# A change to a kernel

A Trainium2 kernel in Tile. Each change is traced through the code before it is run; then its result is given, and at the end why.

## The inputs

From the reference program:

~~~python
D_MODEL = 2048
BATCH = 1
SEQ = 1024
DEPTH = 1
PLE_DIM = 256
ATTN_WIDTH = D_MODEL // 2
POOL_WIDTH = D_MODEL - ATTN_WIDTH
HEAD_DIM = 64
N_HEADS = ATTN_WIDTH // HEAD_DIM
N_KV_HEADS = max(1, N_HEADS // 8)
KV_GROUP = N_HEADS // N_KV_HEADS
WINDOW = 128
BLOCK = WINDOW
POOL_WINDOWS = (2, 4, 8, 16)
N_POOL_GROUPS = len(POOL_WINDOWS)
POOL_GROUP_DIM = POOL_WIDTH // N_POOL_GROUPS
REL_BUCKETS = 32
REL_MAX_DIST = 128
LN_EPS = 1e-5
DEEPNORM_ALPHA = (2.0 * DEPTH) ** 0.25
DEEPNORM_BETA = (8.0 * DEPTH) ** -0.25
Q_COLS = N_HEADS * HEAD_DIM
KV_COLS = N_KV_HEADS * HEAD_DIM
SPLIT_SIZES = (Q_COLS, KV_COLS, KV_COLS, ATTN_WIDTH, POOL_WIDTH, POOL_WIDTH)
SPLIT_POINTS = tuple(int(c) for c in np.cumsum(SPLIT_SIZES)[:-1])
IN_COLS = int(sum(SPLIT_SIZES))
kernel_name = "hymba_swa_sink_pool_deepnorm"
_drawn_inputs = setup_inputs
def setup_inputs(seed: int = 0) -> dict:
    key = jax.random.key(seed)
    ks = jax.random.split(key, 14)
    f32 = jnp.float32
    x = jax.random.normal(ks[0], (BATCH, SEQ, D_MODEL), f32)
    p = jax.random.normal(ks[1], (DEPTH, BATCH, SEQ, PLE_DIM), f32)
    w_in = jax.random.normal(ks[2], (DEPTH, D_MODEL, IN_COLS), f32) * D_MODEL ** -0.5
    b_in = jax.random.normal(ks[3], (DEPTH, IN_COLS), f32) * 0.02
    w_out = jax.random.normal(ks[4], (DEPTH, D_MODEL, D_MODEL), f32) * (D_MODEL ** -0.5 * DEEPNORM_BETA)
    attn_sinks = jax.random.normal(ks[5], (DEPTH, N_HEADS), f32) * 0.5
    rel_bias = jax.random.normal(ks[6], (REL_BUCKETS, N_HEADS), f32) * 0.1
    w_pool = jax.random.normal(ks[7], (DEPTH, N_POOL_GROUPS, POOL_GROUP_DIM, POOL_GROUP_DIM), f32) * POOL_GROUP_DIM ** -0.5
    pool_scale = 1.0 + 0.1 * jax.random.normal(ks[8], (DEPTH, POOL_WIDTH), f32)
    w_ple = jax.random.normal(ks[9], (DEPTH, PLE_DIM, D_MODEL), f32) * PLE_DIM ** -0.5
    w_gate_ple = jax.random.normal(ks[10], (DEPTH, D_MODEL, D_MODEL), f32) * D_MODEL ** -0.5
    ln_gain = 1.0 + 0.02 * jax.random.normal(ks[11], (DEPTH, D_MODEL), f32)
    ln_bias = 0.02 * jax.random.normal(ks[12], (DEPTH, D_MODEL), f32)
    return {"x": x, "p": p, "w_in": w_in, "b_in": b_in, "w_out": w_out,
            "attn_sinks": attn_sinks, "rel_bias": rel_bias, "w_pool": w_pool,
            "pool_scale": pool_scale, "w_ple": w_ple, "w_gate_ple": w_gate_ple,
            "ln_gain": ln_gain, "ln_bias": ln_bias}
def setup_inputs(seed=0):
    import zlib
    import numpy as np
    out = dict(_drawn_inputs(seed))
    spreads = {}
    factors = {'b_in': 8.0,
     'attn_sinks': 61.315,
     'rel_bias': 26.333,
     'pool_scale': 3.58,
     'ln_gain': 8.44,
     'ln_bias': 8.442}
    for name, (base, spread) in spreads.items():
        noise = np.random.default_rng([zlib.crc32(name.encode()), seed]).standard_normal(out[name].shape)
        drawn = base * np.exp(spread * noise) if base else spread * noise
        out[name] = __import__('jax').numpy.asarray(drawn.astype(out[name].dtype))
    for name, factor in factors.items():
        out[name] = (out[name] * factor).astype(out[name].dtype)
    return out
~~~

## The kernel

This version passes the check below. Parts that the changes do not touch are left out, as marked.

~~~python
from contextlib import ExitStack
import numpy as np
import concourse.bass as bass
import concourse.tile as tile
from concourse import mybir
from concourse.masks import make_identity
F32 = mybir.dt.float32
F32R = mybir.dt.float32r
AF = mybir.ActivationFunctionType
ALU = mybir.AluOpType
PSUM = bass.MemoryType.PSUM
DRAM = bass.MemoryType.DRAM
P = 128
T = 512
H = 4 * P
D = 2048
NB = 16
ALPHA = 2.0 ** 0.25
EPS = 1e-5
NEG = -1e30
Q0, KB, VB, GA0, U0, GP0 = 0, 8, 9, 10, 18, 26
C_BIN, C_PS, C_G, C_B, C_SINK, C_HEAD, C_N = 0, 34, 42, 58, 74, 138, 202
UNITS = {"p1": "b11", "p2": "b21", "p6": "t2", "p5": "t1", "p7": "t3", "p3": "b22", "p4": "t4"}
ALONE = ("p1", "p2", "p6", "p5", "p7", "p3", "p4")
BESIDE = ("p1", "p2", "p5", "p6", "p7", "p3", "p4")
PLAIN = ("a11", "a12", "a21", "a22")
BANKS = ("qa", "qb"), ("qa", "qb"), ("sc", "sc")
F1, F2 = 768, 256
class Job:
    def __init__(self, w, b0, b1, half, first, done, tokens=2 * T, plain=False):
        self.w, self.b, self.half, self.first, self.done = w, (b0, b1), half, first, done
        self.tokens, self.plain = tokens, plain
class Layer:
    def __init__(self, ctx, tc, x, p, win, wgate, wout, wple, wpool, cst, rel, out):
        self.tc, self.nc = tc, tc.nc
        self.x, self.p, self.wple, self.wpool, self.rel, self.out = x, p, wple, wpool, rel, out
        self.win, self.wgate, self.wout = win, wgate, wout
        self.ctx = ctx
        self.dram = self.pool("dram", 1, space=DRAM)
        self.ps = self.pool("ps", 1, space=PSUM)
        self.fix = self.pool("fix", 1)
        self.sm = self.pool("sm", 3)
        self.wp = self.pool("w", 4)
        self.rp = self.pool("r", 5)
        self.sp = self.pool("s1", 2)
        self.clock = 0
        self.slot_n = T + 16
        self.todo = {}
        self.n = 0
        self.cst = self.fix.tile([P, C_N], F32, name="cst")
        self.cst_src = cst
        self.groups, self.seq = [], []
        self.raw, self.unit, self.s1 = {}, {}, {}
        self.n_raw = self.n_split = self.n_used = 0
    def pool(self, n, b, ctx=None, **k):
        return (ctx or self.ctx).enter_context(self.tc.tile_pool(name=n, bufs=b, **k))
    def name(self, s):
        self.n += 1
        return f"{s}_{self.n}"
    def tile(self, pool, shape, tag, dt=F32, **k):
        return pool.tile(list(shape), dt, name=self.name(tag), tag=tag, **k)
    def slot(self, dt=F32):
        return self.tile(self.slots, [P, self.slot_n], "s", dt)
    def extra(self, dt=F32):
        return self.tile(self.extras, [P, T], "e", dt)
    def bank(self, tag, bufs, shape=(P, T)):
        return self.tile(self.ps, shape, tag, bufs=bufs)
    def scratch(self, s):
        n = self.name(s)
        return self.dram.tile([P, 2 * T], F32, name=n, tag=n)
    def c(self, i, n=1):
        return self.cst[:, i : i + n]
    def tt(self, out, a, b, op, eng=None):
        return (eng or self.nc.vector).tensor_tensor(out=out, in0=a, in1=b, op=op)
    def ident_act(self, out, a, bias=0.0, scale=1.0):
        self.nc.scalar.activation(out, a, AF.Identity, bias=bias, scale=scale)
    def lo(self, out, a, hi):
        self.tt(out, a, hi.bitcast(F32), ALU.subtract)
    def load(self, out, src):
        self.nc.sync.dma_start(out=out, in_=src)
        return out
    def fetch(self, src, extra=False):
        s = self.extra() if extra else self.slot()
        return self.load(s[:, : src.shape[-1]], src)
    def split(self, src, extra=False):
        n = src.shape[-1]
        hi, lo = ((self.extra if extra else self.slot)(F32R)[:, :n] for _ in range(2))
        self.nc.scalar.copy(out=hi, in_=src)
        self.lo(lo, src, hi)
        return hi, lo
    def after(self, n, fn):
        self.todo.setdefault(self.clock + n, []).append(fn)
    def tick(self):
        self.clock += 1
        for fn in self.todo.pop(self.clock, []):
            fn()
    def drain(self):
        while self.todo:
            self.tick()
    def mm3(self, ps, w, x, start, stop):
        (wh, wl), (xh, xl) = w, x
        mm = self.nc.tensor.matmul
        mm(ps, wh, xh, start=start, stop=False, skip_group_check=True)
        mm(ps, wh, xl, start=False, stop=False, skip_group_check=True)
        mm(ps, wl, xh, start=False, stop=stop, skip_group_check=True)
    def add(self, *jobs):
        order = PLAIN if jobs[0].plain else ALONE if len(jobs) == 1 else BESIDE
        self.groups.append((jobs, order))
        self.seq += [(j, o) for o in order for j in jobs]
    def load_raw(self, job):
        if id(job) not in self.raw:
            self.raw[id(job)] = [self.tile(self.rp, [P, 2 * H], "raw") for _ in range(2)]
            for i in range(2):
                self.load(self.raw[id(job)][i], job.w[job.b[i], job.half])
    def make_unit(self, i):
        job, o = self.seq[i]
        L, nc = self, self.nc
        self.load_raw(job)
        r0, r1 = self.raw[id(job)]
        a11, a12, a21, a22 = r0[:, :H], r0[:, H:], r1[:, :H], r1[:, H:]
        if o in ("p5", "p6") and id(job) not in self.s1:
            s1 = self.s1[id(job)] = self.tile(self.sp, [P, H], "s1")
            L.tt(s1, a21, a22, ALU.add)
            L.tt(a21, a11, a21, ALU.subtract)
            L.tt(a11, s1, a11, ALU.subtract)
            L.tt(a12, a12, a11, ALU.subtract)
        src = {"p1": a11, "p2": a12, "p5": self.s1.get(id(job)), "p6": a11, "p7": a21, "p3": a12, "p4": a22,
               "a11": a11, "a12": a12, "a21": a21, "a22": a22}[o]
        hi, lo = self.tile(self.wp, [P, H], "wh", F32R), self.tile(self.wp, [P, H], "wl", F32R)
# ... lines 130 to 132 left out
        if o in ("p4", "a22"):
            self.raw[id(job)] = None
    def units_to(self, n):
        while self.n_split < min(n, len(self.seq)):
            self.make_unit(self.n_split)
            self.n_split += 1
    def take(self):
        i = self.n_used
        self.n_used += 1
        self.units_to(i + 4)
        return self.unit.pop(i)
    def split_unit(self, u, src):
        hi, lo = (self.tile(self.xp, [P, 4, self.F], f"{u}{s}", F32R) for s in "hl")
        n = 4 // len(src)
        for i, r in enumerate(src):
            h, l = ((t[:, n * i : n * i + n] if n > 1 else t[:, i]) for t in (hi, lo))
            self.nc.scalar.copy(out=h, in_=r)
            self.lo(l, r, h)
        self.x_set[u] = (hi, lo)
    def two(self):
        return self.tile(self.twos, [P, 2, self.F], "two")
    def set_from(self, get, F, keep=None, first=None):
        r = {}
        def fetch(u):
            h, k = int(u[2]) - 1, 2 * (int(u[1]) - 1)
            r[u] = [self.load(self.two(), get(h, k + i)) for i in range(2)]
        def sub(u, a, b, place):
            out = []
            for k in range(2):
                o = r[place][k] if place else self.two()
                self.tt(o, r[a][k], r[b][k], ALU.subtract)
                if keep:
                    self.load(keep[u][k], o)
                out.append(o)
            r[u] = out
        split = lambda u: self.split_unit(u, r[u])
        def begin():
            self.F = F
            if first:
                first(fetch)
                return
            fetch("b11")
            fetch("b21")
        def s0():
            split("b11")
            if not first:
                fetch("b12")
        def s1():
            split("b21")
            sub("t1", "b12", "b11", "b11")
            if not first:
                fetch("b22")
        def s2():
            split("t1")
            sub("t2", "b22", "t1", None if keep else "t1")
        def s3():
            split("t2")
            sub("t3", "b22", "b12", "b12")
        def s4():
            split("t3")
            sub("t4", "b21", "t2", "b21")
        return [begin, s0, s1, s2, s3, s4, lambda: split("b22"), lambda: split("t4")]
    def set_kept(self, get, keep):
        r = {}
        def fetch(i):
            if i < 7:
                u = UNITS[BESIDE[i]]
                h, k = int(u[2:] or 1) - 1, 2 * (int(u[1]) - 1)
                r[u] = []
                for n in range(2):
                    src = keep[u][n] if u in keep else get(h, k + n)
                    r[u] += [self.fetch(src[:, m]) for m in range(2)]
        def step(i):
            u = UNITS[BESIDE[i]]
            self.split_unit(u, r.pop(u))
            fetch(i + 1)
        def begin():
            self.F = T
            fetch(0)
        return [begin] + [lambda i=i: step(i) for i in range(7)]
    def gather(self, dst, ps, first):
        if first:
            self.nc.scalar.copy(out=dst, in_=ps)
        else:
            self.tt(dst, dst, ps, ALU.add)
    def finished(self, job, i, t):
        if job.first is not None:
            self.nc.gpsimd.dma_start(out=t, in_=job.first(job.b[i]), accum_op=ALU.add)
        job.done(job.b[i], t)
    def run_group(self, g, steps=()):
        jobs, order = self.groups[g]
        ahead = [j for js, _ in self.groups[g + 1 : g + 2] for j in js]
        st = {}
        for i, job in enumerate(jobs):
            self.load_raw(job)
            st[job] = dict(tags=BANKS[i], out=[self.new_part(b) for b in job.b])
        for step in steps[:2]:
            step()
        for i, o in enumerate(order):
            for step in steps[i + 2 : i + 3]:
                step()
            for job in jobs:
                self.product(job, o, st[job])
                if i == 2 and job is jobs[-1]:
                    for j in ahead:
                        self.load_raw(j)
                self.tick()
    def product(self, job, o, s):
        c11, c12, c21, c22 = (t[:, h] for t in s["out"] for h in range(2))
        ta, tb = s["tags"]
        wh, wl = self.take()
        xh, xl = self.x_set[UNITS[o]]
        n = xh.shape[-1]
        if o in ("p1", "p2", "p5"):
            s[o] = self.bank(ta if o == "p1" else tb, 2)[:, :n]
        ps = s["p5" if o == "p3" else o if o in s else "p1"]
        for k in range(4):
            f = slice(k * P, (k + 1) * P)
            self.mm3(ps, (wh[:, f], wl[:, f]), (xh[:, k], xl[:, k]), k == 0 and o in s, k == 3)
        if o in ("p1", "p2"):
            self.gather(c11, ps, o == "p1")
        elif o == "p5":
            self.gather(c22, ps, True)
        elif o == "p6":
            self.gather(c12, ps, True)
        elif o == "p7":
            self.gather(c22, ps, False)
        elif o == "p3":
            self.gather(c12, ps, False)
        else:
            self.gather(c21, ps, True)
            for i, t in enumerate(s["out"]):
                self.finished(job, i, t)
    def run_plain(self, g):
        (job,), order = self.groups[g]
# ... lines 268 to 270 left out
        for i in range(2):
            ps = self.bank(BANKS[0][i], 2)[:, :F2]
            for u in range(2):
# ... lines 274 to 277 left out
                if u:
                    t = self.new_part(job.b[i])
                    self.nc.scalar.copy(out=t, in_=ps)
                    self.finished(job, i, t)
                self.tick()
    def k_build(self, g, src):
        nc = self.nc
        s, o = slice(64 * g, 64 * g + 64), slice(64 - 64 * g, 128 - 64 * g)
        for h in range(2):
            kf = src[h]
            self.ident_act(kf[s], kf[s], self.c(C_BIN + KB)[s])
            kh, kl = self.kk[h] = tuple(self.tile(self.kv, [P, T], f"k{i}{h}", F32R) for i in "hl")
            for d in (s, o):
                nc.scalar.copy(out=kh[d], in_=kf[s])
            for d in (s, o):
                self.lo(kl[d], kf[s], kh[s])
    def v_build(self, g, src):
        nc = self.nc
        def build(h):
            vf = src[h]
            ps = self.bank("tr", 1, (P, 4, 2, 64))
            for i in range(4):
                nc.tensor.transpose(ps[:, i].rearrange("p g d -> p (g d)"), vf[:, i * P : (i + 1) * P], self.ident)
            v = self.vv[h] = self.tile(self.kv, [P, 4, P], f"v{h}", F32R)
            nc.scalar.copy(out=v[:, :, 0:64], in_=ps[:, :, g])
            self.lo(v[:, :, 64:128], ps[:, :, g], v[:, :, 0:64])
        for h in range(2):
            self.ident_act(src[h], src[h], self.c(C_BIN + VB))
            self.after(2 + h, lambda h=h: build(h))
    def queries(self, j, c):
        self.ident_act(c, c, self.b8[:, j : j + 1], 0.125)
        self.load(self.qd[j], c.rearrange("p h t -> p (h t)"))
    def heads(self, h, j):
        nc, g = self.nc, j // 4
        st = self.tile(self.sm, [P, 64], "st")
        mx, neg, sk, den, rec = (st[:, 8 * i : 8 * i + 8] for i in range(5))
        qs, sc, pt, pv, pre, bias = [], {}, {}, {}, [], []
        def begin():
            rq = self.fetch(self.qd[j][:, h * T : h * T + T])
            bias.append(self.slot()[:, :T].rearrange("p (e k) -> p e k", e=2))
            self.load(bias[0], self.rel[j])
            qs.extend([self.slot(F32R), self.slot(F32R)])
            a, b = slice(0, 64), slice(64, 128)
            nc.scalar.copy(out=qs[0][a, :T], in_=rq[a, :T])
            self.lo(qs[0][b, :T], rq[a, :T], qs[0][a, :T])
            nc.scalar.copy(out=qs[1][b, :T], in_=rq[b, :T])
            self.lo(qs[1][a, :T], rq[b, :T], qs[1][b, :T])
        def k0(bq):
            return P if h == 0 and bq == 0 else 0
# ... lines 327 to 343 left out
        def shift(bq):
            f = slice(2 * bq, 2 * bq + 4)
            nc.vector.tensor_scalar(out=neg[:, f], in0=mx[:, f], scalar1=-1.0, scalar2=None, op0=ALU.mult)
            self.tt(sk[:, f], self.c(C_SINK + 8 * j + 2 * bq, 4), neg[:, f], ALU.add)
            nc.scalar.activation(sk[:, f], sk[:, f], AF.Exp)
        def softmax(bq):
            z, h2 = k0(bq), slice(2 * bq, 2 * bq + 2)
            for e in range(2):
                i = 2 * bq + e
                nc.scalar.activation(sc[bq][:, e, z:], sc[bq][:, e, z:], AF.Exp, bias=neg[:, i : i + 1],
                                     accum_out=den[:, i : i + 1])
            self.tt(den[:, h2], den[:, h2], sk[:, h2], ALU.add)
            nc.vector.reciprocal(out=rec[:, h2], in_=den[:, h2])
            old, cur = sc[bq][:, :, 0:P], sc[bq][:, :, P:]
            if z == 0:
                self.tt(cur, old, cur, ALU.add, nc.gpsimd)
            for e in range(2):
                i = 2 * bq + e
                nc.scalar.activation(cur[:, e], cur[:, e], AF.Copy, scale=rec[:, i : i + 1])
        def trans(bq):
# ... lines 364 to 371 left out
            for i, a in enumerate((hi, lo)):
                for side, o in enumerate((self.slot(F32R), a)):
                    o = o if side == 0 else a.bitcast(F32R)
                    a4, o4 = (t[:, :T].rearrange("p (c q) -> p c q", c=4) for t in (a, o))
                    sign = 1 if side else -1
                    nc.gpsimd.affine_select(out=o4, in_=a4, pattern=[[0, 4], [sign, P]], compare_op=ALU.is_ge, fill=0.0,
                                            base=0 if side else -1, channel_multiplier=-sign)
                    pt[bq // 2, side, i] = o
        def value(bq):
            if bq % 2 == 0:
# ... lines 382 to 390 left out
            if bq % 2 == 1:
                if not pre:
                    pre.append(self.slot())
                low = self.slot()
                low = low[0:64, :T].rearrange("p (b e q) -> p b e q", b=2, e=2)
                nc.scalar.copy(out=low, in_=ps[64:128])
                f = slice((bq - 1) * P, (bq + 1) * P)
                for e in range(2):
                    o = pre[0][64 * e : 64 * e + 64, f].rearrange("p (b q) -> p b q", b=2)
                    self.tt(o, ps[0:64, :, e], low[:, :, e], ALU.add)
            if bq == 3:
                self.load(self.pre[j][:, h * T : h * T + T], pre[0][:, :T])
        begin()
        for bq in range(4):
            t = 4 * (bq // 2)
            self.after(3 + 2 * bq, lambda bq=bq: score(bq))
            if bq % 2:
                self.after(7 + t, lambda bq=bq: shift(bq - 1))
                self.after(13 + t, lambda bq=bq: trans(bq - 1))
            self.after(8 + t, lambda bq=bq: softmax(bq))
            self.after(18 + t + bq % 2, lambda bq=bq: value(bq))
    def gate_attn(self, j, c):
        nc = self.nc
        nc.scalar.activation(c, c, AF.Silu, bias=self.c(C_BIN + GA0 + j))
        for h in range(2):
            f = slice(h * T, h * T + T)
            pre = self.fetch(self.pre[j][:, f])
            self.tt(pre, pre, c[:, h], ALU.mult, nc.gpsimd)
            self.load(self.cc[j // 2][:, j % 2, f], pre)
    def gate_pool(self, j, c):
        nc = self.nc
        nc.scalar.activation(c, c, AF.Silu, bias=self.c(C_BIN + GP0 + j))
        self.load(self.sgp[j], c.rearrange("p h t -> p (h t)"))
    def pool_u(self, j, c):
        nc, g = self.nc, j // 2
        w = 2 << g
        out = []
        for h in range(2):
            u = self.slot()
            if h == 0:
                nc.gpsimd.memset(u[:, 0:16], 0.0)
            else:
                self.ident_act(u[:, 0:16], c[:, 0, T - 16 :], self.c(C_BIN + U0 + j))
            self.ident_act(u[:, 16:], c[:, h], self.c(C_BIN + U0 + j))
            cur, d, first = u, 1, 1
            while d < w:
                nxt = self.slot()
                end = 2 * d == w
                f = 16 if end else first
                self.tt(nxt[:, f:], cur[:, f:], cur[:, f - d : T + 16 - d], ALU.add)
                cur, d = nxt, 2 * d
                first = first + d
            if h == 0:
                self.tt(cur[:, 16 : 16 + 16], cur[:, 16 : 16 + 16], self.c(C_HEAD + 16 * g, 16), ALU.mult, nc.gpsimd)
            nc.vector.scalar_tensor_tensor(out=cur[:, 16:], in0=cur[:, 16:], scalar=1.0 / w, in1=u[:, 16:],
                                           op0=ALU.mult, op1=ALU.subtract)
            out.append(self.split(cur[:, 16:], 2 * (j % 2) + h < 3))
        self.diff[j] = out
        if j % 2:
            self.after(7, lambda: self.mix(g))
    def mix(self, g):
        nc = self.nc
        f = slice((g % 2) * T, (g % 2) * T + T)
        wh, wl = (t.rearrange("p (k d) -> p k d", k=2) for t in self.split(self.fetch(self.wpool[g // 2][:, f])))
        for h in range(2):
            for e in range(2):
                ps = self.bank("sc", 2)
                for k in range(2):
                    s = slice(e * P, (e + 1) * P)
                    self.mm3(ps, (wh[:, k, s], wl[:, k, s]), self.diff[2 * g + k][h], k == 0, k == 1)
                j = 2 * g + e
                sg = self.fetch(self.sgp[j][:, h * T : h * T + T])
                nc.vector.scalar_tensor_tensor(out=sg, in0=ps, scalar=self.c(C_PS + j), in1=sg, op0=ALU.mult, op1=ALU.mult)
                self.load(self.cc[4 + j // 2][:, j % 2, h * T : h * T + T], sg)
    def embed_in(self):
        self.pp = {}
        for h in range(2):
            for k in range(2):
                r = self.fetch(self.p[h][:, k])
                hi, lo = ((self.extra if 4 * h + 2 * k + i < 6 else self.slot)(F32R)[:, :T] for i in range(2))
                self.nc.scalar.copy(out=hi, in_=r)
                self.lo(lo, r, hi)
                self.pp[h, k] = (hi, lo)
    def embed_w(self, i):
        if i < 8:
            f = slice((i % 2) * T, (i % 2) * T + T)
            self.we[i] = [t.rearrange("p (b k m) -> p b k m", b=2, k=2) for t in self.split(self.fetch(self.wple[i // 2][:, f]))]
    def embed(self, j, c):
        nc = self.nc
        nc.scalar.activation(c, c, AF.Sigmoid)
        def rest(h):
            ps = self.bank("sc", 2)
            for k in range(2):
                self.mm3(ps, tuple(t[:, j % 2, k] for t in self.we[j // 2]), self.pp[h, k], k == 0, k == 1)
            xx = self.fetch(self.xb(h, j))
            self.tt(c[:, h], c[:, h], ps, ALU.mult)
            nc.vector.scalar_tensor_tensor(out=c[:, h], in0=xx, scalar=ALPHA, in1=c[:, h], op0=ALU.mult, op1=ALU.add)
            if h:
                self.load(self.r[j], c.rearrange("p h t -> p (h t)"))
        for h in range(2):
            self.after(1 + 2 * (j % 2) + h, lambda h=h: rest(h))
        if j % 2:
            self.after(1, lambda: self.embed_w(j // 2 + 1))
    def xb(self, h, k):
        return self.x[h, k // 2][:, k % 2]
    def norm_begin(self, n, at, new):
        return dict(n=n, at=at, new=new, d={}, first=[], s=None,
                    cut=[(i, min(i + T, n)) for i in range(0, n, T)])
    def norm_add(self, L, j, d):
        L["d"][j] = d
        L["first"].append(d)
        k = len(L["first"])
        if k == 2:
            L["sum"] = L["new"]("sum")
            self.tt(L["sum"], L["first"][0], d, ALU.add)
        elif 2 < k <= 4:
            self.tt(L["sum"], L["sum"], d, ALU.add)
        if L["s"] is not None:
            self.tt(d, d, L["s"], ALU.subtract)
            self.tt(L["sum"], L["sum"], d, ALU.add)
            self.norm_square(L, d)
    def norm_sum(self, L, j, d):
        L["d"][j] = d
        k = len(L["d"])
        if k == 2:
            L["sum"] = L["new"]("sum")
            self.tt(L["sum"], L["first"][0], d, ALU.add)
        elif k > 2:
            self.tt(L["sum"], L["sum"], d, ALU.add)
        L["first"].append(d)
    def norm_centre(self, L):
        L["c"] = L["new"]("sh")
        self.norm_spread(L, L["c"], self.mean, L["sum"])
    def norm_deviation(self, L, j):
        d = L["d"][j]
        self.tt(d, d, L["c"], ALU.subtract)
        self.norm_square(L, d)
    def norm_square(self, L, d):
        if "sq" not in L:
            L["sq"] = L["new"]("sq")
            self.nc.scalar.activation(L["sq"], d, AF.Square)
            return
        q = L["new"]("q")
        self.nc.scalar.activation(q, d, AF.Square)
        self.tt(L["sq"], L["sq"], q, ALU.add, self.nc.gpsimd)
    def norm_spread(self, L, out, w, src):
        for i, e in L["cut"]:
            ps = self.bank("sc", 2)[:, : e - i]
            self.nc.tensor.matmul(ps, w, src[:, i:e], start=True, stop=True)
            self.nc.scalar.copy(out=out[:, i:e], in_=ps)
    def norm_shift(self, L):
        nc = self.nc
        m4 = L["new"]("m4")
# ... lines 544 to 553 left out
    def norm_mean(self, L):
        nc, n = self.nc, L["n"] // P
        ps = self.bank("pv", 1, (P, 16))
        st = self.tile(self.sm, [P, 64], "st")
        mom, msq, var, L["rstd"] = st[:, : 2 * n], st[:, 16 : 16 + n], st[:, 24 : 24 + n], st[:, 32 : 32 + n]
        parts = (L["sq"],) if "c" in L else (L["sq"], L["sum"])
# ... lines 560 to 572 left out
    def norm_scale(self, L):
        nc, n = self.nc, L["n"] // P
        dg = L["new"]("q")
        for b in range(n):
            f = slice(b * P, b * P + P)
            nc.scalar.activation(dg[:, f], self.ident, AF.Copy, scale=L["rstd"][:, b : b + 1])
        L["a"] = L["new"]("sum")
        self.norm_spread(L, L["a"], self.ones, dg)
    def norm_out(self, L, j, e1=None, e2=None):
        d = L["d"].pop(j)
        if "m" in L:
            self.tt(d, d, L["m"], ALU.subtract, e1)
        self.tt(d, d, L["a"], ALU.mult, e2)
        self.ident_act(d, d, self.c(C_B + j), self.c(C_G + j))
        for i, e in L["cut"]:
            h, f = divmod(L["at"] + i, T)
            self.load(self.out[h, j][:, f : f + e - i], d[:, i:e])
    def run(self):
        nc, tc, fix = self.nc, self.tc, self.fix
        warm = fix.tile([P, 256], F32R, name="warm")
# ... lines 593 to 598 left out
        self.qd = [self.scratch("q") for _ in range(8)]
        self.pre = [self.scratch("pre") for _ in range(8)]
        self.sgp = [self.scratch("sgp") for _ in range(8)]
        self.r = [self.scratch("r") for _ in range(NB)]
        kvd = {b: self.scratch("kv") for b in (KB, VB)}
        co = [self.scratch("co") for _ in range(NB)]
        self.cc = [self.dram.tile([P, 2, 2 * T], F32, name=f"cc{i}", tag=f"cc{i}") for i in range(8)]
        kept = {u: [self.dram.tile([P, 2, T], F32, name=f"{u}{k}", tag=f"{u}{k}") for k in range(2)] for u in ("t1", "t2", "t3", "t4")}
# ... lines 607 to 610 left out
        halves = lambda t: t.rearrange("p (h t) -> p h t", h=2)
        store = lambda w: hid if w is win else gat
        qkv = [(win, *p) for p in [(KB, VB)] + pairs(Q0, 4)]
        ga, gp, u = ([(win, *p) for p in pairs(b, 4)] for b in (GA0, GP0, U0))
        rest = gp + u + ga[:1] + [(wgate, *p) for p in pairs(0, 8)] + ga[1:]
        def keep(where):
            return lambda b, c: self.load(where[b], flat(c))
        def kept_part(where):
            return lambda b: halves(where[b])
        def finish(b, c):
            if b in (KB, VB):
                self.load(kvd[b], flat(c))
            else:
                self.queries(b - Q0, c)
        def consume(w):
            def done(b, c):
                if w is wgate:
                    self.embed(b, c)
                elif b >= GP0:
                    self.gate_pool(b - GP0, c)
                elif b >= U0:
                    self.pool_u(b - U0, c)
                else:
                    self.gate_attn(b - GA0, c)
            return done
        def jobs(todo, half, first, done, tokens=2 * T):
            return [Job(w, b0, b1, half, first(w), done(w), tokens) for w, b0, b1 in todo]
        s1 = jobs(qkv, 0, lambda w: None, lambda w: keep(hid))
        s2 = jobs(qkv, 1, lambda w: kept_part(hid), lambda w: finish)
        s2 += jobs(rest, 1, lambda w: None, lambda w: keep(store(w)))
        s3 = jobs(rest, 0, lambda w: kept_part(store(w)), consume)
        mixed = [(wout, *p) for p in pairs(0, 8)]
        s4 = jobs(mixed, 1, lambda w: kept_part(self.r), lambda w: keep(co))
        s5 = jobs(mixed, 0, lambda w: lambda b: co[b][:, :F1].rearrange("p (h t) -> p h t", h=2), lambda w: lambda b, c: self.norm_first(b, c), F1)
        s6 = [Job(w, b0, b1, 0, lambda b: co[b][:, F1:], lambda b, c: self.norm_second(b, c), F2, plain=True) for w, b0, b1 in mixed]
        self.add(*s1[:3])
        self.add(*s1[3:])
        for s in (s2, s3, s4, s5):
            self.add(*s[:2])
            for j in s[2:-2]:
                self.add(j)
            self.add(*s[-2:])
        for j in s6:
            self.add(j)
        n2, n3, n4, n5 = (len(s) - 2 for s in (s2, s3, s4, s5))
        most = ExitStack()
        self.xp = self.pool("x", 1, most, reuse_waits="tile")
        self.new_part = lambda b: self.tile(self.pp_, [P, 2, T], "part")
        work = ExitStack()
        self.pp_ = self.pool("p1", 6, work, reuse_waits="tile")
        r1 = self.pool("r1", 1, work, reuse_waits="tile")
        self.twos = self.pool("twos", 9, work, reuse_waits="tile")
        xs = [lambda h, k, k0=k0: self.x[h, k0 + k] for k0 in (0, 4)]
        for job in s1[:3]:
            self.raw[id(job)] = [self.tile(self.rp if job is not s1[2] or i else r1, [P, 2 * H], "raw") for i in range(2)]
        def piece(job, t, f):
            self.load(self.raw[id(job)][t][:, f], job.w[job.b[t], job.half][:, f])
        lo, up, all_ = slice(0, H), slice(H, 2 * H), slice(0, 2 * H)
        def first(fetch):
            piece(s1[0], 0, lo)
            fetch("b11")
            piece(s1[1], 0, lo)
            piece(s1[2], 0, lo)
            piece(s1[0], 0, up)
            fetch("b21")
            piece(s1[1], 0, up)
            piece(s1[2], 0, up)
            fetch("b12")
            for job in s1[:3]:
                piece(job, 1, all_)
            fetch("b22")
            self.load(self.cst, self.cst_src)
            self.units_to(4)
        self.run_group(0, self.set_from(xs[0], T, kept, first))
        self.ident = fix.tile([P, P], F32, name="ident")
        make_identity(nc, self.ident)
        self.ones4 = fix.tile([P, P], F32R, name="ones4")
        nc.gpsimd.memset(self.ones4.bitcast(F32), 1.0 / 512)
        self.ones = fix.tile([P, P], F32, name="ones")
        nc.gpsimd.memset(self.ones, 1.0)
        self.mean = fix.tile([P, P], F32, name="mean")
        nc.gpsimd.memset(self.mean, 1.0 / D)
        self.mhalf = fix.tile([P, 8], F32, name="mhalf")
        nc.gpsimd.memset(self.mhalf, -0.5)
        self.b8 = fix.tile([P, 8], F32, name="b8")
        nc.gpsimd.tensor_scalar(out=self.b8, in0=self.c(C_BIN, 8), scalar1=0.125, scalar2=1.0, op0=ALU.mult, op1=ALU.mult)
        self.run_group(1)
        g = 2
        self.run_group(g, self.set_from(xs[1], T))
        work.close()
        work, over = ExitStack(), ExitStack()
        self.pp_ = self.pool("p", 5, work, reuse_waits="tile")
        self.slots = self.pool("slots", 16, work, reuse_waits="tile")
        self.kv = self.pool("kv", 1, over, reuse_waits="tile")
        def build_kv(b, build, group):
            build(group, [self.fetch(kvd[b][:, h * T : h * T + T]) for h in range(2)])
        t = 8
        self.after(1, lambda: build_kv(KB, self.k_build, 0))
        self.after(2, lambda: build_kv(VB, self.v_build, 0))
        for i in range(16):
            self.after(t + 10 * i, lambda i=i: self.heads(i % 2, i // 2))
        self.after(t + 70 + 11, lambda: build_kv(KB, self.k_build, 1))
        self.after(t + 70 + 25, lambda: build_kv(VB, self.v_build, 1))
        for i in range(1, n2):
            self.run_group(g + i)
        g += n2
        for i in range(n3):
            if i == 3:
                over.close()
                over = ExitStack()
                self.extras = self.pool("e2", 6, over, reuse_waits="tile")
            if self.groups[g + i + 1][0][0].b[0] == 0 and i < n3 - 1:
                self.after(1, self.embed_in)
                self.after(2, lambda: self.embed_w(0))
            self.run_group(g + i, () if i else self.set_kept(xs[0], kept))
        g += n3
        self.drain()
        over.close()
        work.close()
        work = ExitStack()
        self.pp_ = self.pool("p2", 6, work, reuse_waits="tile")
        self.twos = self.pool("twos1", 9, work, reuse_waits="tile")
        pooled = self.set_from(lambda h, k: self.cc[4 + k][:, :, h * T : h * T + T], T)
        for i in range(n4):
            self.run_group(g + i, () if i else pooled)
        g += n4
        work.close()
        most.close()
        tail = ExitStack()
        half = F1 // 2
        pool = lambda n, b: self.pool(n, b, tail, reuse_waits="tile")
        self.xp, lns, de, dd, self.twos = pool("x1", 1), pool("ln", 1), pool("de", 8), pool("dd", 8), pool("twos2", 9)
        self.new_part = lambda b: self.tile(dd if b < 8 else de, [P, 2, F1 // 2], "d")
        one = self.norm_begin(F1, 0, lambda kind: self.tile(lns, [P, F1], "q" if kind == "m4" else kind, F32R if kind == "m4" else F32,
                                                                     bufs=2 if kind in ("q", "m4") else 1))
        self.norm_first = lambda b, c: self.norm_sum(one, b, flat(c))
        attended = self.set_from(lambda h, k: self.cc[k][:, :, h * half : h * half + half], half)
        for i in range(n5):
            self.run_group(g + i, () if i else attended)
        g += n5
        hi, lo = ([self.tile(self.xp, [P, 4, half], f"{u}{s}", F32R).rearrange("p k t -> p (k t)") for u in ("b11", "b21")] for s in "hl")
        self.F = half
        for k in range(4):
            r = self.load(self.two()[:, :, :F2], self.cc[k][:, :, F1:])
            f = slice((k % 2) * 2 * F2, (k % 2) * 2 * F2 + 2 * F2)
            h, l = (t[k // 2][:, f].rearrange("p (k t) -> p k t", k=2) for t in (hi, lo))
            nc.scalar.copy(out=h, in_=r)
            self.lo(l, r, h)
        self.x_plain = lambda k: tuple(t[k // 4][:, (k % 4) * F2 : (k % 4) * F2 + F2] for t in (hi, lo))
        rest_ = [self.tile(self.xp, [P, 4, half], u).rearrange("p k t -> p (k t)") for u in ("t1h", "t1l", "t2h", "t2l")]
        cell = lambda i: rest_[i // 6][:, (i % 6) * F2 : (i % 6) * F2 + F2]
        self.new_part = lambda b: cell(b)
        turn = {"sum": [16, 17], "sq": [18], "sh": [19, 20], "q": [21, 22]}
        def new(kind):
            if kind == "m4":
                return self.tile(self.twos, [P, 2, half], "two", F32R)[:, 0, :F2]
            turn[kind].append(turn[kind].pop(0))
            return cell(turn[kind][-1])
        two = self.norm_begin(F2, F1, new)
        self.norm_second = lambda b, c: self.norm_add(two, b, c)
        self.after(1, lambda: self.norm_centre(one))
        for j in range(NB):
            self.after(2 + j // 2, lambda j=j: self.norm_deviation(one, j))
        self.after(12, lambda: self.norm_mean(one))
        self.after(13, lambda: self.norm_scale(one))
        for j in range(NB):
            self.after(15 + j, lambda j=j: self.norm_out(one, j))
        for i in range(8):
            if i == 2:
                self.after(1, lambda: self.norm_shift(two))
            self.run_plain(g + i)
        self.drain()
        self.norm_mean(two)
        self.norm_scale(two)
        for j in range(NB):
            e = nc.gpsimd if j % 3 == 2 else None
            self.norm_out(two, j, e, e)
        tail.close()
def _bucket(d):
    large = 16 + (np.log(np.float32(max(d, 1)) / np.float32(16)) / np.float32(np.log(8.0)) * np.float32(16)).astype(np.int32)
    return d if d < 16 else min(int(large), 31)
def _blocks(w):
    return np.ascontiguousarray(w.reshape(2, 8, P, -1, P).transpose(3, 0, 2, 1, 4)).reshape(-1, 2, P, 1024)
def _layout(x, p, w_in, b_in, w_out, attn_sinks, rel_bias, w_pool, pool_scale, w_ple, w_gate_ple, ln_gain, ln_bias):
    a = {}
    a["x"] = x[0].reshape(2, T, 8, 2, P).transpose(0, 2, 4, 3, 1)
    a["p"] = p[0, 0].reshape(2, T, 2, P).transpose(0, 3, 2, 1)
    a["win"] = _blocks(w_in[0])
    a["wgate"] = _blocks(w_gate_ple[0])
    a["wout"] = _blocks(w_out[0])
    a["wple"] = w_ple[0].reshape(2, P, 4, 4, P).transpose(2, 1, 3, 0, 4).reshape(4, P, 1024)
# ... lines 802 to 815 left out
def build(nc, tc, a, out):
    with ExitStack() as ctx:
        Layer(ctx, tc, a["x"], a["p"], a["win"], a["wgate"], a["wout"], a["wple"], a["wpool"], a["cst"], a["rel"], out).run()
def kernel(**inputs):
    import concourse.bacc as _bacc
    from concourse.bass_utils import run_bass_kernel_spmd as _run
    arrays = _layout(**{k: np.asarray(v) for k, v in inputs.items()})
    nc = _bacc.Bacc("TRN2", target_bir_lowering=False, num_devices=1, dynamic_dma_scratch_size=1024)
    a = {k: nc.dram_tensor(f"in_{k}", v.shape, F32, kind="ExternalInput").ap() for k, v in arrays.items()}
    out = nc.dram_tensor("out_0", (2, NB, P, T), F32, kind="ExternalOutput").ap()
    with tile.TileContext(nc) as tc:
        build(nc, tc, a, out)
    r = _run(nc, [{f"in_{k}": v for k, v in arrays.items()}], core_ids=[0])
    o = r.results[0]["out_0"]
    return np.ascontiguousarray(o.transpose(0, 3, 1, 2)).reshape(1, 1024, D)
~~~

## The check

Each version is built for the chip and then run in the instruction-level simulator with its race detector on. The run must end, and the outputs must be finite and agree with the reference within bounds. A version can fail by a data race, a semaphore race, a deadlock, NaN or inf, wrong values, a read of memory that it has not written, or a refusal by the build. The simulator fills memory that was never written with NaN and refuses most reads of bytes that still belong to an earlier tile. Tile gives a tile its slot at its first write; tiles of one tag take their slots in the order in which the code first writes them, while other ready work may be reordered; a deadlock over slots is found when the kernel is built.

## Change 1, to the kernel above

~~~diff
--- before.py
+++ after.py
@@ -54,6 +54,8 @@
         self.n_raw = self.n_split = self.n_used = 0
     def pool(self, n, b, ctx=None, **k):
         return (ctx or self.ctx).enter_context(self.tc.tile_pool(name=n, bufs=b, **k))
+    def work_pool(self, n, b, ctx):
+        return self.pool(n, b, ctx, side="right", reuse_waits="tile")
     def name(self, s):
         self.n += 1
         return f"{s}_{self.n}"
@@ -171,17 +173,13 @@
             if first:
                 first(fetch)
                 return
-            fetch("b11")
-            fetch("b21")
+            for u in ("b11", "b21", "b12", "b22"):
+                fetch(u)
         def s0():
             split("b11")
-            if not first:
-                fetch("b12")
         def s1():
             split("b21")
             sub("t1", "b12", "b11", "b11")
-            if not first:
-                fetch("b22")
         def s2():
             split("t1")
             sub("t2", "b22", "t1", None if keep else "t1")
@@ -205,10 +203,11 @@
         def step(i):
             u = UNITS[BESIDE[i]]
             self.split_unit(u, r.pop(u))
-            fetch(i + 1)
+            fetch(i + 2)
         def begin():
             self.F = T
             fetch(0)
+            fetch(1)
         return [begin] + [lambda i=i: step(i) for i in range(7)]
     def gather(self, dst, ps, first):
         if first:
@@ -216,9 +215,11 @@
         else:
             self.tt(dst, dst, ps, ALU.add)
     def finished(self, job, i, t):
-        if job.first is not None:
-            self.nc.gpsimd.dma_start(out=t, in_=job.first(job.b[i]), accum_op=ALU.add)
-        job.done(job.b[i], t)
+        if job.first is None:
+            job.done(job.b[i], t)
+            return
+        self.nc.gpsimd.dma_start(out=t, in_=job.first(job.b[i]), accum_op=ALU.add)
+        self.after(3, lambda: job.done(job.b[i], t))
     def run_group(self, g, steps=()):
         jobs, order = self.groups[g]
         ahead = [j for js, _ in self.groups[g + 1 : g + 2] for j in js]
@@ -226,14 +227,14 @@
         for i, job in enumerate(jobs):
             self.load_raw(job)
             st[job] = dict(tags=BANKS[i], out=[self.new_part(b) for b in job.b])
-        for step in steps[:2]:
+        for step in steps[:1]:
             step()
         for i, o in enumerate(order):
-            for step in steps[i + 2 : i + 3]:
+            for step in steps[i + 1 : i + 2]:
                 step()
             for job in jobs:
                 self.product(job, o, st[job])
-                if i == 2 and job is jobs[-1]:
+                if i == (2 if len(jobs) + len(ahead) > 2 else 0) and job is jobs[-1]:
                     for j in ahead:
                         self.load_raw(j)
                 self.tick()
@@ -415,7 +416,7 @@
         for h in range(2):
             f = slice(h * T, h * T + T)
             pre = self.fetch(self.pre[j][:, f])
-            self.tt(pre, pre, c[:, h], ALU.mult, nc.gpsimd)
+            self.tt(pre, pre, c[:, h], ALU.mult)
             self.load(self.cc[j // 2][:, j % 2, f], pre)
     def gate_pool(self, j, c):
         nc = self.nc
@@ -447,7 +448,7 @@
             out.append(self.split(cur[:, 16:], 2 * (j % 2) + h < 3))
         self.diff[j] = out
         if j % 2:
-            self.after(7, lambda: self.mix(g))
+            self.after(9, lambda: self.mix(g))
     def mix(self, g):
         nc = self.nc
         f = slice((g % 2) * T, (g % 2) * T + T)
@@ -657,9 +658,9 @@
         self.xp = self.pool("x", 1, most, reuse_waits="tile")
         self.new_part = lambda b: self.tile(self.pp_, [P, 2, T], "part")
         work = ExitStack()
-        self.pp_ = self.pool("p1", 6, work, reuse_waits="tile")
-        r1 = self.pool("r1", 1, work, reuse_waits="tile")
-        self.twos = self.pool("twos", 9, work, reuse_waits="tile")
+        self.pp_ = self.work_pool("p1", 6, work)
+        r1 = self.work_pool("r1", 1, work)
+        self.twos = self.work_pool("twos", 9, work)
         xs = [lambda h, k, k0=k0: self.x[h, k0 + k] for k0 in (0, 4)]
         for job in s1[:3]:
             self.raw[id(job)] = [self.tile(self.rp if job is not s1[2] or i else r1, [P, 2 * H], "raw") for i in range(2)]
@@ -681,7 +682,9 @@
             fetch("b22")
             self.load(self.cst, self.cst_src)
             self.units_to(4)
-        self.run_group(0, self.set_from(xs[0], T, kept, first))
+        begin, *steps = self.set_from(xs[0], T, kept, first)
+        begin()
+        self.run_group(0, steps)
         self.ident = fix.tile([P, P], F32, name="ident")
         make_identity(nc, self.ident)
         self.ones4 = fix.tile([P, P], F32R, name="ones4")
@@ -694,59 +697,76 @@
         nc.gpsimd.memset(self.mhalf, -0.5)
         self.b8 = fix.tile([P, 8], F32, name="b8")
         nc.gpsimd.tensor_scalar(out=self.b8, in0=self.c(C_BIN, 8), scalar1=0.125, scalar2=1.0, op0=ALU.mult, op1=ALU.mult)
+        begin, *steps = self.set_from(xs[1], T)
+        begin()
         self.run_group(1)
         g = 2
-        self.run_group(g, self.set_from(xs[1], T))
+        self.run_group(g, steps)
         work.close()
-        work, over = ExitStack(), ExitStack()
-        self.pp_ = self.pool("p", 5, work, reuse_waits="tile")
-        self.slots = self.pool("slots", 16, work, reuse_waits="tile")
-        self.kv = self.pool("kv", 1, over, reuse_waits="tile")
+        parts, work, over = ExitStack(), ExitStack(), ExitStack()
+        self.pp_ = pp = self.work_pool("p", 5, parts)
+        self.slots = self.work_pool("slots", 16, work)
+        self.kv = self.work_pool("kv", 1, over)
         def build_kv(b, build, group):
             build(group, [self.fetch(kvd[b][:, h * T : h * T + T]) for h in range(2)])
         t = 8
         self.after(1, lambda: build_kv(KB, self.k_build, 0))
         self.after(2, lambda: build_kv(VB, self.v_build, 0))
         for i in range(16):
-            self.after(t + 10 * i, lambda i=i: self.heads(i % 2, i // 2))
-        self.after(t + 70 + 11, lambda: build_kv(KB, self.k_build, 1))
-        self.after(t + 70 + 25, lambda: build_kv(VB, self.v_build, 1))
+            self.after(t + 9 * i, lambda i=i: self.heads(i % 2, i // 2))
+        self.after(t + 63 + 10, lambda: build_kv(KB, self.k_build, 1))
+        self.after(t + 63 + 24, lambda: build_kv(VB, self.v_build, 1))
+        begin, *steps = self.set_kept(xs[0], kept)
         for i in range(1, n2):
+            if i == n2 - 1:
+                begin()
             self.run_group(g + i)
         g += n2
+        pooled, *make_pooled = self.set_from(lambda h, k: self.cc[4 + k][:, :, h * T : h * T + T], T)
         for i in range(n3):
             if i == 3:
                 over.close()
                 over = ExitStack()
-                self.extras = self.pool("e2", 6, over, reuse_waits="tile")
+                self.extras = self.work_pool("e2", 6, over)
             if self.groups[g + i + 1][0][0].b[0] == 0 and i < n3 - 1:
                 self.after(1, self.embed_in)
                 self.after(2, lambda: self.embed_w(0))
-            self.run_group(g + i, () if i else self.set_kept(xs[0], kept))
+            if i == n3 - 1:
+                over.close()
+                work.close()
+                work = ExitStack()
+                self.slots = self.work_pool("slots1", 4, work)
+                self.twos = self.work_pool("twos1", 9, work)
+                pooled()
+            self.run_group(g + i, () if i else steps)
         g += n3
-        self.drain()
-        over.close()
-        work.close()
-        work = ExitStack()
-        self.pp_ = self.pool("p2", 6, work, reuse_waits="tile")
-        self.twos = self.pool("twos1", 9, work, reuse_waits="tile")
-        pooled = self.set_from(lambda h, k: self.cc[4 + k][:, :, h * T : h * T + T], T)
+        half = F1 // 2
+        attended, *make_attended = self.set_from(lambda h, k: self.cc[k][:, :, h * half : h * half + half], half)
         for i in range(n4):
-            self.run_group(g + i, () if i else pooled)
+            if i == 1:
+                work.close()
+                work = ExitStack()
+                self.twos = self.work_pool("twos2", 8, work)
+                d0 = self.work_pool("d0", 5, work)
+            if i == n4 - 1:
+                attended()
+            self.run_group(g + i, () if i else make_pooled)
         g += n4
-        work.close()
         most.close()
         tail = ExitStack()
-        half = F1 // 2
         pool = lambda n, b: self.pool(n, b, tail, reuse_waits="tile")
-        self.xp, lns, de, dd, self.twos = pool("x1", 1), pool("ln", 1), pool("de", 8), pool("dd", 8), pool("twos2", 9)
-        self.new_part = lambda b: self.tile(dd if b < 8 else de, [P, 2, F1 // 2], "d")
-        one = self.norm_begin(F1, 0, lambda kind: self.tile(lns, [P, F1], "q" if kind == "m4" else kind, F32R if kind == "m4" else F32,
-                                                                     bufs=2 if kind in ("q", "m4") else 1))
+        self.xp, lns, d2 = pool("x1", 1), pool("ln", 1), pool("d2", 6)
+        def new_d(b):
+            if b < 5:
+                return self.tile(d0, [P, 2, half], "d")
+            if b >= 10:
+                return self.tile(d2, [P, 2, half], "d")
+            return self.tile(pp, [P, 2 * T], "part")[:, :F1].rearrange("p (h t) -> p h t", h=2)
+        self.new_part = new_d
+        one = self.norm_begin(F1, 0, lambda kind: self.tile(lns, [P, F1], kind, bufs=2 if kind == "q" else 1))
         self.norm_first = lambda b, c: self.norm_sum(one, b, flat(c))
-        attended = self.set_from(lambda h, k: self.cc[k][:, :, h * half : h * half + half], half)
         for i in range(n5):
-            self.run_group(g + i, () if i else attended)
+            self.run_group(g + i, () if i else make_attended)
         g += n5
         hi, lo = ([self.tile(self.xp, [P, 4, half], f"{u}{s}", F32R).rearrange("p k t -> p (k t)") for u in ("b11", "b21")] for s in "hl")
         self.F = half
@@ -786,6 +806,8 @@
             e = nc.gpsimd if j % 3 == 2 else None
             self.norm_out(two, j, e, e)
         tail.close()
+        work.close()
+        parts.close()
 def _bucket(d):
     large = 16 + (np.log(np.float32(max(d, 1)) / np.float32(16)) / np.float32(np.log(8.0)) * np.float32(16)).astype(np.int32)
     return d if d < 16 else min(int(large), 31)
~~~

### Trace

1. The diff in order:
   - `work_pool`: pools with `side="right"`.
   - `set_from` and `set_kept`: fetches move earlier; tags `two` and `s`.
   - `finished`: for jobs with `first`, `job.done` moves to `after(3)`.
   - `run_group`: one step runs before the loop instead of two, and raw prefetch timing changes.
   - `gate_attn`: the multiply moves to VectorE.
   - `pool_u`: `mix` moves from 7 to 9 ticks later.
   - `run`: pools are reopened on the right, the head spacing goes from 10 to 9, and `begin` calls are hoisted. Pools `slots1`, `twos1`, `twos2`, `d0`, `d2` serve later phases. `new_d` draws from three pools, and the closes move.

2. Pool nesting. On the right, `p` opens first, then `slots`, then `kv` or `e2`. At `i == n3 - 1`, `over` closes, then `work`, then `slots1` and `twos1` open. At `i == 1` of the next loop, `work` closes and `twos2` and `d0` open. `most` closes the last left pool, `x`. The closes are last-in first-out on each side.

3. Space, in the two tightest phases.
   - Tail: `x1` 14 × 6144 = 86016; `ln` 5 × 3072 = 15360; `d2` 18432; `p` 20480; `twos2` 24576; `d0` 15360. Sum 180224.
   - Always open: `w` 16384, `raw` 20480, `s1` 4096, together 40960. Visible `fix` and `sm` tiles come to about 4736. Total near 225920.
   - Heads phase: 114688 + 20480 + 33792 + 12288 = 181248, as before; with 45696, about 226944.
   - The Trainium skill's SBUF page gives 224 KiB active per partition, 229376 bytes, less descriptor scratch; the kernel asks for a scratch of 1024. Both phases fit what is visible, so no refusal shows here.

4. Deferred `done` against `kvd`. Let group 2 end at clock C. Its job 0 finishes at C−2, so its stores fire at C+1. `build_kv(KB)` is registered later for the same tick, so it stands behind them in the list. VB is fetched at C+2. Queries 0 and 1 are stored at C+2 and read from C+8 on. The stores precede the fetches.

5. Head spacing 9. Head 7 starts at t+63, with its last score at t+72; the new K build is at t+73, and head 8 first scores at t+75. Head 7's last value is at t+86; V builds land at t+89 and t+90. Head 8 has h=0 and takes its first value at t+90, after the h=0 build. The order matches the earlier version. Slot pressure in `score`, `trans` and `value` depends on lines left out, so no count is concluded there.

6. `gate_attn` on VectorE: `pre` and `c` are both SBUF tiles spanning all partitions from 0, so the operands are legal.

7. `extras` under the new delays. The pool has 6 slots of tag `e`, opened at `i == 3`. The list is `rest = gp + u + ga[:1] + [wgate...] + ga[1:]`, 4+4+1+8+3 = 20 jobs. Group i holds `s3[i+1]` for the single jobs, so u0..u3 are groups 3..6, ga0 is group 7, and gate 0 is group 8. Each u job calls `pool_u` for two j. The flag `2 * (j % 2) + h < 3` is true three times, so 3 × 2 = 6 extras per job. `embed_in` takes 6 more through `4 * h + 2 * k + i < 6`.

8. Middle trip, u0 then u1. If u0's last product runs at clock c, `pool_u` is at c+3 and `mix` at c+12. u1's `pool_u` is at c+10, before `mix(0)`. Question: do u1's extras block `mix(0)`? They wait for `mix(0)` to read the old six. `mix(0)` needs `s` slots written after those of u1's `pool_u`. With extras blocked, the held `s` tiles are three `cur`, u1's fourth hi/lo pair and u0's fourth pair: 7 of 16. `mix(0)` needs no later extra, and ready work may move ahead. This pair therefore clears.

9. Last trip, u3 in group 6, last product at clock c.
   - Before the change, `pool_u` for j = 6, 7 ran at c, taking the extras of `diff` 6 and 7. `embed_in` was registered in group 7 (start clock c+1) by `after(1)`, thus c+2. `mix(3)` ran at c+7. The tag order was `diff` then `pp`, and `mix(3)` released `diff` for `pp`.
   - After it, `pool_u` for j = 6, 7 runs at c+3, while `if self.groups[g + i + 1][0][0].b[0] == 0` still fires at i = 7 and `embed_in` still runs at c+2. The code now writes six `pp` extras before the six of `diff` 6 and 7.

10. Question: are the `pp` extras released before `diff` 6/7 needs them? Their readers are in `embed`: `self.mm3(ps, ..., self.pp[h, k], ...)`, for every j from 0 to 15. u2's extras go free through `mix(2)` at c+5, and all six slots pass to `pp`. The split for `pool_u(6)` then needs an `e` slot, and each of the six is held until the last embed that reads it, near the end of the gate jobs. So `pool_u(6)` cannot write its hi tile first.

11. Question: can all the embeds run while `diff` 6/7 waits?
    - `mix(3)` is called at c+12 and opens `ps = self.bank("sc", 2)`, whose first write is a matmul reading `self.diff[2 * g + k][h]`, that is `diff[6]` (then `diff[7]`). It cannot be written yet.
    - Gate 0 finishes at c+14, `embed(0)` runs at c+17, and `rest` at c+18 opens `ps = self.bank("sc", 2)`, the same tag.
    - Tiles of one tag are first written in code order, so embed's bank waits behind `mix(3)`'s banks.
    - The cycle is: `diff[6]` extra waits for `pp` release; `pp` waits for embed matmuls; embed's `sc` bank waits for `mix(3)`'s bank; that matmul waits for `diff[6]`.
    Reordering of other ready work does not help, since every edge is a data dependency or a slot in tag order. No later close frees the slots: `over.close()` at `i == n3 - 1` is itself after the embeds' reads.

12. Remaining places. `d0`, `pp` and `d2` give parts 0–4, 5–9 and 10–15 their own slots: 5, 5 and 6. `pooled()` at the last group of s3 loads `cc[4..7]`, written by the `mix` calls earlier in code. Neither adds an earlier failure.

13. Weighing. The visible space and the nesting hold, and the reordered DRAM traffic stays store before load. The one fault is the swap of `embed_in` and the last `pool_u`, which gives a closed wait over the six `e` slots and the `sc` banks. It follows from call order alone, so it holds on any schedule and should be found at build as a slot deadlock.

Verdict before the run: it deadlocks (chance of passing: 5 in 100).

### Result

The version deadlocked.

~~~text
DeadlockException: Deadlock detected!
Tile s_1657_8391 (needed by I-8393, InstTensorTensor from kernel.py::76) is waiting for a slot of tag 's' of pool 'slots' (bufs=16); all of that tag's slots are held by s_1572_8068, s_1573_8069, s_1604_8239, s_1607_8245, s_1610_8251, s_1614_8259, s_1615_8260, s_1623_8290, s_1630_8307, s_1637_8323, s_1645_8343, s_1646_8344, s_1648_8349, s_1649_8350, s_1655_8388, s_1656_8390.
Tile sc_1662_8416 (needed by I-8417, InstMatmult from kernel.py::105) is waiting for a slot of tag 'sc' of pool 'ps' (bufs=2); all of that tag's slots are held by sc_1658_8394, sc_1660_8405.
Tile e_1606_8242 (needed by I-8244, InstTensorTensor from kernel.py::76) is waiting for a slot of tag 'e' of pool 'e2' (bufs=6); all of that tag's slots are held by e_1554_8025, e_1560_8039, e_1561_8040, e_1566_8054, e_1567_8055, e_1605_8241.
Tile raw_1782_9098 (needed by I-9100, InstDMACopy from kernel.py::82) is waiting for a slot of tag 'raw' of pool 'r' (bufs=5); all of that tag's slots are held by raw_1715_8719, raw_1716_8720, raw_1748_8908, raw_1749_8909, raw_1781_9097.
Tile part_1711_8700 (needed by I-8794, InstTensorCopy from kernel.py::214) is waiting for a slot of tag 'part' of pool 'p' (bufs=5); all of that tag's slots are held by part_1597_8215, part_1598_8216, part_1673_8496, part_1674_8497, part_1710_8699.
Tile wh_1750_8912 (needed by I-8914, InstTensorCopy from kernel.py::132) is waiting for a slot of tag 'wh' of pool 'w' (bufs=4); all of that tag's slots are held by wh_1720_8743, wh_1727_8777, wh_1741_8869, wh_1745_8890.
Tile qb_1762_8970 (needed by I-8971, InstMatmult from kernel.py::105) is waiting for a slot of tag 'qb' of pool 'ps' (bufs=2); all of that tag's slots are held by qb_1729_8781, qb_1752_8916.
If the tiles on a line above must be live at the same time, raise bufs= for their tag or give some of them another tag.
  line 848, in kernel: with tile.TileContext(nc) as tc:
~~~

## Trying a fix

The early `embed_in`, with `embed_w(0)` behind it, is the source, but the message closes one `mix` earlier than step 11. `s_1657` is the low half of `mix(2)`'s weights. `embed_in` ran before `mix(2)`: `e_1606` waits for u2's extras `e_1554` to `e_1567`. All 16 `s` slots are held: 2 of `diff[5]`, 3 fetches of `p`, 2 of `pp`, 3 sums and 2 halves of u3, 2 of `embed_w(0)`, 2 of `mix(2)`. The repair must put `embed_in` after `mix(3)` (c+12) and before the first `rest` (c+18); its own `after` calls decide that. Deferred `done` slips likewise past two fixed delays: `norm_centre(one)` precedes the last `norm_sum`, two ticks after group end against three, and `norm_shift(two)` precedes the fourth `norm_add`. Both need `after(2)`.

~~~diff
--- before.py
+++ after.py
@@ -730,6 +730,6 @@
                 self.extras = self.work_pool("e2", 6, over)
             if self.groups[g + i + 1][0][0].b[0] == 0 and i < n3 - 1:
-                self.after(1, self.embed_in)
-                self.after(2, lambda: self.embed_w(0))
+                self.after(12, self.embed_in)
+                self.after(13, lambda: self.embed_w(0))
             if i == n3 - 1:
                 over.close()
@@ -789,5 +789,5 @@
         two = self.norm_begin(F2, F1, new)
         self.norm_second = lambda b, c: self.norm_add(two, b, c)
-        self.after(1, lambda: self.norm_centre(one))
+        self.after(2, lambda: self.norm_centre(one))
         for j in range(NB):
             self.after(2 + j // 2, lambda j=j: self.norm_deviation(one, j))
@@ -798,5 +798,5 @@
         for i in range(8):
             if i == 2:
-                self.after(1, lambda: self.norm_shift(two))
+                self.after(2, lambda: self.norm_shift(two))
             self.run_plain(g + i)
         self.drain()
~~~

`embed_in` moves to c+13 and `embed_w(0)` to c+14, so both `mix` calls come first. At `mix(2)` seven `s` slots are held; three for weights and four for `sg` make 14 of 16. `diff` extras free before `pp` asks. Each norm call lands in the tick of the last deferred `done` and was registered after it. No space is added. The risk is a later fault in the four-slot `slots1`, the tail pools or a left-out line that the deadlock hid. Chance of passing: 80 in 100.

The patched version passed the check.

The run confirms that the build no longer deadlocks and that the check passes; the patched version was not run on a chip. The first hunk cures the fault. "The repair must put `embed_in` after `mix(3)`" is too strong: the `e` order asks only that it follow `pool_u` at c+3, and a place after `mix(2)` at c+5 also keeps its fetches and halves out of the `s` count at that `mix`. The "two ticks after group end against three" count from the last product; from the clock at which the group has ended they are one and two. Neither `norm` hunk was tested alone, so neither is proven.

## Why change 1 failed

Tiles of one tag get their slots in the order in which the code first writes them, so a call that asks for a scarce tag may come before the call that releases it only if the releasing call can still run: its tiles must not stand behind tiles that wait for that release, and enough slots of every other tag must be left for it. In the passing version `pool_u` at c+3 still precedes `mix(2)` at c+5, with seven `s` slots held. In change 1 `embed_in` at c+2 and `embed_w(0)` at c+3 add seven more, and `mix(2)` finds two free slots where its weights need three. Before the change, `pool_u` ran at once and `mix` seven ticks later: `mix(2)` was called at c and `embed_in` at c+2.

By the printed clocks, a fixed delay that consumes a deferred `done` has to be as late as that `done`. No run shown here isolates this second rule.

On a chip. The build stops while the instructions are being ordered, so no program exists and nothing reaches a chip.

The trace in hindsight. The forecast was right. Steps 9 to 11 reached the early `embed_in`, but placed the lock too late. Step 10: "u2's extras go free through `mix(2)` at c+5, and all six slots pass to `pp`" is false: `mix(2)` itself stalls, and five of u2's extras are still held. Step 13's "The one fault is the swap of `embed_in` and the last `pool_u`" misses `embed_in` ahead of `mix(2)`, and the two norm calls that come before the last deferred `done`. Step 8's count of 7 was not repeated for u2 and u3, where it is 14 before `mix(2)`. Step 11's `mix(3)` cycle was not reached; the patched version lacks it, since `embed_in` at c+13 follows `pool_u` at c+3. Step 5's slot pressure rested on left-out lines. Step 3's "two tightest phases" is also inexact: `x`, `p`, `slots1` and `twos1` together take 114688 + 20480 + 8448 + 36864 = 180480, a little more than the tail's 180224, though still less than the heads phase, so its conclusion stands.

To carry over. When callbacks that share slots are delayed, list every call by clock up to the one that releases the scarce tag, and count the slots still held there, including fetches that wait for another tag, before adding what the releasing call itself needs.
